# A change to a kernel

A Trainium2 kernel in raw Bass. Each change is traced through the code before it is run; then its result is given, and at the end why.

## The inputs

From the reference program:

~~~python
D_MODEL = 1024
BATCH = 1
SEQ = 512
DEPTH = 1
MLA_HEADS = 8
MLA_NOPE = 64
MLA_ROPE = 32
MLA_V = 64
MLA_QK = MLA_NOPE + MLA_ROPE
MLA_Q_RANK = 384
MLA_KV_RANK = 256
ROPE_THETA = 10000.0
NSA_HEADS = 8
NSA_KV_HEADS = 2
NSA_GROUP = NSA_HEADS // NSA_KV_HEADS
NSA_HEAD_DIM = 64
N_BRANCH = 3
CMP_BLOCK = 32
CMP_STRIDE = 16
CMP_HIDDEN = 128
SEL_BLOCK = 64
SEL_TOP_N = 16
WINDOW = 512
FORCE_SCORE = 1e4
REL_BUCKETS = 32
REL_MAX_DIST = 128
D_FF = 4 * D_MODEL
Q_BLOCK = 128
SEL_Q_BLOCK = 64
EPS = 1e-6
MLA_OUT = MLA_HEADS * MLA_V
NSA_OUT = NSA_HEADS * NSA_HEAD_DIM
MIX_WIDTH = MLA_OUT + NSA_OUT
IN_SPLIT_SIZES = (MLA_Q_RANK, MLA_KV_RANK, MLA_ROPE, NSA_HEADS * NSA_HEAD_DIM,
                  2 * N_BRANCH * NSA_KV_HEADS * NSA_HEAD_DIM, N_BRANCH * NSA_HEADS)
D_IN = sum(IN_SPLIT_SIZES)
kernel_name = "hymba_mla_nsa_hybrid_block"
_drawn_inputs = setup_inputs
def setup_inputs(seed: int = 0) -> dict:
    key = jax.random.key(seed)
    ks = jax.random.split(key, 21)
    L = DEPTH
    def nrm(k, shape, scale):
        return jax.random.normal(k, shape, jnp.float32) * scale
    def gain(k, shape):
        return 1.0 + 0.01 * jax.random.normal(k, shape, jnp.float32)
    return {
        "x": nrm(ks[0], (BATCH, SEQ, D_MODEL), 1.0),
        "ln1_g": gain(ks[1], (L, D_MODEL)),
        "w_in": nrm(ks[2], (L, D_MODEL, D_IN), D_MODEL ** -0.5),
        "mla_cq_norm_g": gain(ks[3], (L, MLA_Q_RANK)),
        "mla_ckv_norm_g": gain(ks[4], (L, MLA_KV_RANK)),
        "mla_w_uq": nrm(ks[5], (L, MLA_Q_RANK, MLA_HEADS * MLA_QK), MLA_Q_RANK ** -0.5),
        "mla_w_ukv": nrm(ks[6], (L, MLA_KV_RANK, MLA_HEADS * (MLA_NOPE + MLA_V)), MLA_KV_RANK ** -0.5),
        "mla_q_gain": gain(ks[7], (L, MLA_QK)),
        "mla_k_gain": gain(ks[8], (L, MLA_QK)),
        "nsa_q_gain": gain(ks[9], (L, NSA_HEAD_DIM)),
        "nsa_k_gain": gain(ks[10], (L, N_BRANCH, NSA_HEAD_DIM)),
        "nsa_cmp_pe": nrm(ks[11], (L, 2, CMP_BLOCK, NSA_HEAD_DIM), 0.1),
        "nsa_cmp_w1": nrm(ks[12], (L, 2, CMP_BLOCK * NSA_HEAD_DIM, CMP_HIDDEN), (CMP_BLOCK * NSA_HEAD_DIM) ** -0.5),
        "nsa_cmp_w2": nrm(ks[13], (L, 2, CMP_HIDDEN, NSA_HEAD_DIM), CMP_HIDDEN ** -0.5),
        "rel_bias": nrm(ks[14], (REL_BUCKETS, NSA_HEADS), 0.5),
        "grp_norm_mla": gain(ks[15], (L, MLA_OUT)),
        "grp_norm_nsa": gain(ks[16], (L, NSA_OUT)),
        "w_o": nrm(ks[17], (L, MIX_WIDTH, D_MODEL), MIX_WIDTH ** -0.5),
        "ln2_g": gain(ks[18], (L, D_MODEL)),
        "w_up": nrm(ks[19], (L, D_MODEL, D_FF), D_MODEL ** -0.5),
        "w_down": nrm(ks[20], (L, D_FF, D_MODEL), D_FF ** -0.5),
    }
def setup_inputs(seed=0):
    import zlib
    import numpy as np
    out = dict(_drawn_inputs(seed))
    spreads = {}
    factors = {'ln1_g': 4.749,
     'mla_cq_norm_g': 8.0,
     'mla_ckv_norm_g': 7.623,
     'mla_q_gain': 8.0,
     'mla_k_gain': 8.0,
     'nsa_q_gain': 8.0,
     'nsa_k_gain': 8.0,
     'grp_norm_mla': 8.0,
     'grp_norm_nsa': 8.0,
     'ln2_g': 7.643}
    for name, (base, spread) in spreads.items():
        noise = np.random.default_rng([zlib.crc32(name.encode()), seed]).standard_normal(out[name].shape)
        drawn = base * np.exp(spread * noise) if base else spread * noise
        out[name] = __import__('jax').numpy.asarray(drawn.astype(out[name].dtype))
    for name, factor in factors.items():
        out[name] = (out[name] * factor).astype(out[name].dtype)
    return out
~~~

## The kernel

This version passes the check below. Parts that the changes do not touch are left out, as marked.

~~~python
from contextlib import ExitStack
import concourse.bass as bass
import numpy as np
from concourse import mybir
F32 = mybir.dt.float32
F32R = mybir.dt.float32r
ALU = mybir.AluOpType
ACT = mybir.ActivationFunctionType
AX = mybir.AxisListType
P = 128
D_MODEL, SEQ, D_FF = 1024, 512, 4096
NT = SEQ // P
KD = D_MODEL // P
HEADS = 8
NOPE, ROPE, QK, VD = 64, 32, 96, 64
Q_RANK, KV_RANK = 384, 256
# ... lines 17 to 20 left out
BUCKETS, MAX_DIST = 32, 128
# ... lines 22 to 25 left out
IN_BLOCKS = {
    "cq": [(0, Q_RANK)],
    "ckv": [(Q_RANK, KV_RANK + ROPE)],
    "nq": [(Q_RANK + KV_RANK + ROPE, HEADS * HD)],
    "nkv": [(_KV + 256, 512)],
# ... lines 31 to 38 stand in the diff
        out.extend((what, i, width, split) for i in range(first, count))
    add("cq", 4, 2 * BLOCK_COLS["cq"])
    add("ckv", 4, 2 * BLOCK_COLS["ckv"])
# ... lines 42 to 44 left out
    add("nq", 4, 2 * BLOCK_COLS["nq"], first=2)
    add("nkv", 4, 2 * BLOCK_COLS["nkv"])
    add("cmp", 4, 2 * BLOCK_COLS["cmp"])
# ... lines 48 to 64 stand in the diff
FAR_LEAST = CMP_STRIDE * (NC - 1) + CMP_BLOCK - 1
VEC = NEAR + FAR
class Signal:
    def __init__(self, nc, ctx, name, known, step=1):
        self.sem = ctx.enter_context(nc.semaphore(name))
        self.name, self.known, self.step, self.count = name, known, step, 0
    def mark(self, key=0):
        self.count += self.step
        self.known[self.name, key] = self.count
        return self.sem, self.step
    def at(self, key=0):
        return self.sem, self.known.get((self.name, key), self.step)
UNITS = [("mla", t, h) for t in range(NT) for h in range(HEADS)]
# ... lines 78 to 98 left out
STARTED = 4
# ... lines 100 to 112 left out
PAIR_QUERIES = {26: 3, N_MLA + 11: 2, N_MLA + 23: 1, N_MLA + 34: 0}
DENSE = [("cq", t) for t in range(NT)] + [("ckv", t) for t in range(NT)]
DENSE += [("uq", t, c) for t in range(NT) for c in range(2)]
# ... lines 116 to 134 stand in the diff
ROW_SPLITS = {3: (13, 14, 15, 16), 5: (17,), 7: (18, 19)}
UNIT_SPLITS = {2: (20,), 3: (21,)}
# ... lines 137 to 169 left out
def four_of(n):
    last = [k for k in range(n + 1) if out_of(k) == out_of(n)][-4:]
# ... lines 172 to 177 left out
for _kind, _ in OUTS:
# ... lines 179 to 191 left out
CONST_COLS = _at
def build(nc, a, out, known):
    with ExitStack() as ctx:
        base = (nc.sbuf_base + 63) // 64 * 64
        top = [base]
        def place(name, cols, dt=F32, at=None, parts=P):
            off = top[0] if at is None else at
            if at is None:
                top[0] += cols * 4
            assert off + cols * 4 <= nc.sbuf_usable_end, (name, off)
            return nc.alloc_sbuf_tensor_at(name, [parts, cols], dt, offset=off)[:, :]
        def psum(name):
            return ctx.enter_context(nc.psum_tensor(name, [P, 512], F32))[:, :]
        def signal(name, step=1):
            return Signal(nc, ctx, name, known, step)
        x_pad = place("x", NT * (D_MODEL + 4)).rearrange("p (t d) -> p t d", t=NT)
        x, x_eps, x_square = x_pad[:, :, 0:D_MODEL], x_pad[:, :, D_MODEL:D_MODEL + 1], x_pad[:, :, 0:D_MODEL + 1]
        raw = place("raw", RAW * 1024).rearrange("p (s n) -> p s n", s=RAW)
        w_hi = place("w_hi", RING * 1024, F32R).rearrange("p (s n) -> p s n", s=RING)
        w_lo = place("w_lo", RING * 1024, F32R).rearrange("p (s n) -> p s n", s=RING)
        act_hi = place("act_hi", KD * SEQ, F32R).rearrange("p (k s) -> p k s", k=KD)
        act_lo = place("act_lo", KD * SEQ, F32R).rearrange("p (k s) -> p k s", k=KD)
        r_mla = top[0]
# ... lines 215 to 225 left out
        r_work = top[0]
# ... lines 227 to 236 left out
        consts = place("consts", CONST_COLS)
# ... lines 238 to 247 left out
        onehot = place("onehot", VEC, at=r_mk + 2560, parts=33)
# ... lines 249 to 277 left out
        pt_more = place("pt_more", 4 * 512, at=base + 6144).rearrange("p (b n) -> p b n", b=4)
        pt_x = place("pt_x", 4 * 512, at=base + 2 * 4112).rearrange("p (b n) -> p b n", b=4)
# ... lines 280 to 289 stand in the diff
            if n == APART:
# ... lines 291 to 296 stand in the diff
        def group_gains(n):
            i = PIECES[n][1]
# ... lines 299 to 317 left out
        D, T, S, O = banks[0:2], banks[2:4], banks[4:6], banks[6:8]
        TD = T + D
        x_in = [signal(f"x_in{t}", 16) for t in range(NT)]
        x_back, x_rest = signal("x_back", 16), signal("x_rest", 16)
        raw_in = [signal(f"raw_in{s}", 16) for s in range(RAW)]
        ident_in = signal("ident_in", 16)
        consts_in, gain1_in, gainc_in = signal("consts_in", 16), signal("gain1_in", 16), signal("gainc_in", 16)
# ... lines 325 to 370 stand in the diff
            places = 8 if paired(out_of(n)) else 4
            i = n % places
# ... lines 373 to 392 left out
        def _(sp):
            def load_x(t):
                sp.dma_start(x[:, t, :], a["x"][t * P:(t + 1) * P, :]).then_inc(*x_in[t].mark())
            sp.dma_start(gain_row, a["gain_ln1"]).then_inc(*gain1_in.mark())
            for n, (what, i, width, split) in enumerate(PIECES):
                if n < NT:
# ... lines 399 to 405 stand in the diff
                        sp.dma_start(x[:, t, :], a["x"][t * P:(t + 1) * P, :]).then_inc(*x_back.mark(t))
                if n == PIECE_AT["wo", 5]:
                    sp.wait_ge(*mixed.at(LAST_OF[OUTS.index(("win", 3))]))
                    for t in range(2, NT):
                        sp.dma_start(x[:, t, :], a["x"][t * P:(t + 1) * P, :]).then_inc(*x_rest.mark(t))
                if n == 3:
# ... lines 412 to 428 stand in the diff
            pool.memset(x_eps, (D_MODEL * EPS) ** 0.5).then_inc(*pool_step.mark("eps"))
            pool.memset(consts[0:33, CONST_AT["rel"][0]:CONST_AT["rel"][0] + 8], MASKED).then_inc(*pool_step.mark("rel0"))
            pool.wait_ge(*pool_step.at("rel0"))
            pool.dma_start(const("rel", 32), a["rel_bias"]).then_inc(*onehot_in.mark("rel"))
            def rsqrt(key, out_, in_, width, after=None):
                pool.tensor_scalar(in_, in_, 1.0 / width, EPS, ALU.mult, ALU.add).then_inc(*pool_step.mark(("ms", key)))
# ... lines 435 to 441 left out
            pool.dma_start(onehot, a["onehot"]).then_inc(*onehot_in.mark("table"))
            pool.wait_ge(*consts_in.at())
            pool.tensor_scalar(const("g_q"), const("g_q"), -float(QK) ** -0.5, 1.0, ALU.mult, ALU.mult).then_inc(*pool_step.mark("gq"))
            pool.tensor_scalar(const("g_nq"), const("g_nq"), -float(HD) ** -0.5, 1.0, ALU.mult, ALU.mult).then_inc(*pool_step.mark("gnq"))
# ... lines 446 to 504 left out
            pool.memset(k_cmp, 0.0).then_inc(*pool_step.mark("zeros"))
# ... lines 506 to 509 left out
            def mix_row_of(g, t):
# ... lines 511 to 519 left out
                src = o_mla[:, t, :] if g == 0 else o_nsa[:, t % 2, :]
                pool.tensor_scalar(mix_row[:, i % 2, :], src, rs_mix[:, at:at + 1], 1.0, ALU.mult, ALU.mult).then_inc(*mix_done.mark((g, t)))
# ... lines 522 to 535 left out
            mix_row_of(1, 1)
            ln2_rsqrt(2)
# ... lines 538 to 543 stand in the diff
            def split_hi(n):
                width, hi = PIECES[n][2], halves_of(n)[0]
                act.wait_ge(*raw_in[n % RAW].at(n))
                if n == APART:
                    act.wait_ge(*mix_done.at((0, NT - 1)))
                elif SPLIT_AT[n] >= RING:
                    act.wait_ge(*used_by(SPLITS[SPLIT_AT[n] - RING]))
# ... lines 551 to 556 left out
                ins.then_inc(*hi_done.mark(n))
            def after(group):
                for n in SPLIT_AFTER.get(group, ()):
                    split_hi(n)
            def to_hi(key, dst, cols, width):
                act.wait_ge(*turned.at(key))
                src = TD[bank_of("T", key)][:, 0:cols * width].rearrange("p (k s) -> p k s", k=cols)
                if key[0] == "mix":
                    src = backwards(src)
                act.activation(dst, src, ACT.Copy).then_inc(*turn_hi.mark(key))
# ... lines 567 to 600 left out
            def latent_hi(name, t):
                lo, n = (0, 3) if name == "cq" else (3, 2)
# ... lines 603 to 761 left out
            last = len(UNITS)
# ... lines 763 to 803 left out
            to_hi(("mix", 1, 0), act_hi[:, 4:8, 0:P], 4, P)
            ln_his(1, [1])
            after(("wo", 1, 0, 0))
# ... lines 807 to 825 stand in the diff
                width, (hi, lo) = PIECES[n][2], halves_of(n)
                dve.wait_ge(*hi_done.at(n))
                if PIECES[n][0] == "wo":
                    for j, gain in enumerate(group_gains(n)):
                        cols = slice(512 * j, 512 * j + 512)
# ... lines 831 to 835 left out
                ins.then_inc(*lo_done.mark(n))
            def after(group):
                for n in SPLIT_AFTER.get(group, ()):
                    split_lo(n)
            def to_lo(key, dst, hi, cols):
                dve.wait_ge(*turn_hi.at(key))
                src = TD[bank_of("T", key)][:, 0:cols * P].rearrange("p (k s) -> p k s", k=cols)
                if key[0] == "mix":
                    src = backwards(src)
                dve.tensor_tensor(dst, src, hi.bitcast(F32), ALU.subtract).then_inc(*turn_lo.mark(key))
            def ln1_rows(t):
                dve.wait_ge(*rsqrt_done.at(("ln1", t)))
                for half in range(2):
                    cols = slice(512 * half, 512 * half + 512)
# ... lines 850 to 853 left out
                    dve.scalar_tensor_tensor(ln_row[:, t % 2, cols], x[:, t, cols], rs_ln[:, t:t + 1], D[half],
                                             ALU.mult, ALU.mult).then_inc(*scaled.mark(("ln1", t, half)))
# ... lines 856 to 872 left out
            def vec_out_of(j):
                lo, hi = 512 * j, min(512 * (j + 1), VEC)
                dve.wait_ge(*turned.at("vec"))
                dve.tensor_copy(bias_vec[:, lo:hi], TD[bank_of("T", ("vec", j))][32 * j:32 * j + 8, 0:hi - lo]).then_inc(*dve_step.mark(f"vec{j}"))
            def latent_row(name, t):
                lo, hi, c = (0, Q_RANK, t) if name == "cq" else (Q_RANK, Q_RANK + KV_RANK, NT + t)
# ... lines 879 to 986 left out
                dve.tensor_copy(pt_of(n)[:, 0:nk], TD[bank_of("T", ("p", n))][:, 0:nk]).then_inc(*dve_pt.mark(n))
# ... lines 988 to 1182 left out
                    dve.tensor_copy(gates, TD[bank_of("T", "gates")][:, 0:NT * 24].rearrange("p (t n) -> p t n", t=NT)).then_inc(*dve_step.mark("gates"))
# ... lines 1184 to 1186 left out
                    dve.tensor_copy(bias_c[:, :, g, :], TD[bank_of("T", ("bc", g))].rearrange("p (t n) -> p t n", t=NT)).then_inc(*dve_step.mark(("bc", g)))
            def residual(g, t, c):
# ... lines 1189 to 1195 left out
                xs = x[:, t, 512 * c:512 * c + 512]
                dve.tensor_tensor(xs, D[bank_of("D", ("wo", g, t, c))], xs, ALU.add).then_inc(*x2_done.mark((g, t, c)))
            last = len(UNITS)
            for n in range(last + 9):
# ... lines 1200 to 1204 left out
                if n - 2 >= N_MLA and n - 2 < last and UNITS[n - 2][0] == "cmp":
                    t, m = UNITS[n - 2][1], out_of(n - 2)
                    dve.wait_ge(*probs.at(n - 2))
                    dve.tensor_reduce(den[:, 8 * (m % 4):8 * (m % 4) + 8], p_buf[:, (n - 2) % 2, 0:256].rearrange("p (h c) -> p h c", h=HEADS),
                                      AX.X, ALU.add).then_inc(*dve_step.mark(("den", t)))
# ... lines 1210 to 1236 left out
            dve.tensor_scalar(mix_row[:, 1, :], o_nsa[:, 0, :], rs_mix[:, NT:NT + 1], None, ALU.mult).then_inc(*mixed_last.mark())
# ... lines 1238 to 1241 left out
            after(("wo", 1, 0, 0))
            residual(1, 0, 1)
# ... lines 1244 to 1275 stand in the diff
            def take(kind, key, freed_by):
                users = bank_users[kind]
                if len(users) >= 2:
                    sig, k = users[-2]
                    pe.wait_ge(*sig.at(k))
# ... lines 1281 to 1292 stand in the diff
                return halves_of(n)
            def used(ins, what, i):
                ins.then_inc(*piece_used.mark(PIECE_AT[what, i]))
            def turn(key, tiles, freed_by, kind="T", step=P):
# ... lines 1297 to 1312 left out
            def project(block_, t, pieces=range(4)):
# ... lines 1314 to 1317 left out
                dst = D[known["bank", "D", key]][:, 0:n]
# ... lines 1319 to 1328 left out
            def expand(name, t, c):
                k0, kn, w = (0, 3, 4 * QK) if name == "uq" else (3, 2, 4 * (NOPE + VD))
                key = (name, t, c)
                dst = take("D", key, (copied, key))[:, 0:w]
# ... lines 1333 to 1345 left out
            def latent_part(name, i, t):
                n = BLOCK_COLS[name]
                dst = latent_bank(t)[:, 0:n]
# ... lines 1349 to 1543 left out
            def compress(u):
                if u == 0:
                    pe.wait_ge(*copied.at(("cmp", NT - 1)))
# ... lines 1547 to 1564 left out
            def project_out(g, t, c, j):
# ... lines 1566 to 1569 left out
                dst = D[known["bank", "D", key]]
# ... lines 1571 to 1575 left out
                                (h[:, k * 512:(k + 1) * 512], l[:, k * 512:(k + 1) * 512]), j == 0 and k == 0, j == 1 and k == 1)
                if j:
# ... lines 1578 to 1586 stand in the diff
                    pe.matmul(dst, h[:, ws], act_lo[:, k, cols], start=False, stop=False)
                    ins = pe.matmul(dst, l[:, ws], act_hi[:, k, cols], start=False, stop=k == KD - 1)
                return ins
            last = len(UNITS)
            for n in range(last + 10):
# ... lines 1592 to 1621 left out
                for t in (3, 2):
                    if n - N_MLA == LN2_AT[t][2]:
# ... lines 1624 to 1683 stand in the diff
    large = np.log(np.maximum(n, 1).astype(np.float32) / np.float32(exact)) / np.float32(np.log(MAX_DIST / exact))
    large = np.minimum(exact + (large * np.float32(BUCKETS - exact)).astype(np.int32), BUCKETS - 1)
    return np.where(n < exact, n, large)
def shape_constants():
    p = np.arange(P)
    mask = np.where(SEQ - 1 - p[:, None] - np.arange(SEQ)[None, :] >= 0, 0.0, MASKED).astype(np.float32)
    half = ROPE // 2
# ... lines 1691 to 1695 left out
    onehot = np.zeros((BUCKETS + 1, VEC), np.float32)
    onehot[t5_bucket(dist), np.arange(VEC)] = -1.0
    onehot[:, dist < 0] = 0.0
    onehot[BUCKETS, dist < 0] = 1.0
    return np.eye(P, dtype=np.float32), mask, rope.reshape(P, -1), onehot
def kernel(**inputs):
    import concourse.bacc as bacc
    from concourse.bass_utils import run_bass_kernel_spmd
    v = {k: np.asarray(x) for k, x in inputs.items()}
# ... lines 1705 to 1712 stand in the diff
        elif what in ("uq", "ukv"):
            part = v["mla_w_" + what][0][i * P:(i + 1) * P]
        elif what == "w1":
            part = chunks(v["nsa_cmp_w1"][0, i // 2, 8 * P * (i % 2):8 * P * (i % 2 + 1)])
# ... lines 1717 to 1729 stand in the diff
    g_grp = np.concatenate([v["grp_norm_mla"].reshape(-1), v["grp_norm_nsa"].reshape(-1)]).reshape(-1, P).T
    consts = np.concatenate([ident, mask, rope, rows(v["mla_q_gain"]), rows(v["mla_k_gain"]), rows(v["nsa_q_gain"]),
# ... lines 1732 to 1738 stand in the diff
    arrays = {k: np.ascontiguousarray(x) for k, x in arrays.items()}
    known = {}
    for _ in range(2):
        nc = bacc.Bacc("TRN2", target_bir_lowering=False, num_devices=1)
        ins = {k: nc.dram_tensor(k, x.shape, mybir.dt.from_np(x.dtype), kind="ExternalInput").ap() for k, x in arrays.items()}
# ... lines 1744 to 1747 left out
~~~

## The check

Each version is built for the chip and then run in the instruction-level simulator with its race detector on. The run must end, and the outputs must be finite and agree with the reference within bounds. A version can fail by a data race, a semaphore race, a deadlock, NaN or inf, wrong values, a read of memory that it has not written, or a refusal by the build. The simulator fills memory that was never written with NaN and refuses most reads of bytes that still belong to an earlier tile.

## Change 1, to the kernel above

~~~diff
--- before.py
+++ after.py
@@ -31,8 +31,19 @@
     "cmp": [(_KV, 256), (_KV + 768, 24)],
 }
 BLOCK_COLS = {b: sum(n for _, n in cols) for b, cols in IN_BLOCKS.items()}
-UP_HALF = D_FF // P // 2
+N_UP = D_FF // P
 RAW, RING = 3, 5
+STEPS = N_UP // 4
+JOBS = [(m, i) for i in range(STEPS) for m in ("m2", "m5", "m1")]
+JOBS += [(m, i) for i in range(STEPS) for m in (("m3", "m4", "m6", "m7") if i else ("m3", "m6", "m7", "m4"))]
+JOB_AT = {job: d for d, job in enumerate(JOBS)}
+FACTOR = {"m1": ((0, 0), (1, 1)), "m2": ((1, 1), (1, 0)), "m5": ((0, 1), (0, 0)), "m3": ((0, 0), None),
+          "m4": ((1, 1), None), "m6": ((1, 0), (0, 0)), "m7": ((0, 1), (1, 1))}
+DIFFS = [job for job in JOBS if FACTOR[job[0]][1]]
+SUMS = {"m3": (1, 3), "m4": (2, 0), "m6": (0, 1), "m7": (2, 3)}
+SUM_JOBS = JOBS[3 * STEPS:]
+MORE, S_RING, S_TMP = 4, 8, 3
+FIRST_UP = N_UP - RING
 def weight_pieces():
     out = []
     def add(what, count, width, split=True, first=0):
@@ -48,17 +59,20 @@
     add("wo", 3, 1024)
     add("w1", 4, 1024, False)
     add("wo", 8, 1024, first=3)
-    for half in range(2):
-        add(("up", half), UP_HALF, 1024)
-        for c in range(2):
-            add(("down", half, c), UP_HALF // 2, 1024)
+    add("up", N_UP, 1024)
+    for i in range(STEPS):
+        out.extend(("quad", (q, i), 1024, False) for q in (0, 3))
+    out.extend(("sum", job, 1024, False) for job in JOBS[3 * STEPS:])
     return out
 PIECES = weight_pieces()
 PIECE_AT = {(what, i): n for n, (what, i, _, _) in enumerate(PIECES)}
 X_AGAIN = PIECE_AT["w1", 3]
-APART = PIECE_AT[("up", 0), 0]
+APART = PIECE_AT["up", 0]
 SPLIT_AT = {n: m for m, n in enumerate(n for n, p in enumerate(PIECES) if p[3] and n != APART)}
 SPLITS = list(SPLIT_AT)
+N_WEIGHTS = PIECE_AT["quad", (0, 0)]
+COPY_FROM = PIECE_AT["cmp", 0]
+Y_ORDER = [(0, 1), (1, 1), (2, 0), (3, 0), (2, 1), (3, 1), (0, 0), (1, 0)]
 TAP = CMP_STRIDE + SEQ + CMP_STRIDE
 NEAR = 640
 FAR = SEQ + SEQ - CMP_STRIDE
@@ -116,19 +130,15 @@
 DENSE += [("ukv", t, c) for t in range(NT) for c in range(2)]
 DENSE += [("nkv", t) for t in range(NT)] + [("cmp", t) for t in range(NT)]
 DENSE += [("wo", *job) for job in WO_JOBS]
-for _h in range(2):
-    DENSE += [("up", _h, f) for f in range(UP_HALF)]
-    DENSE += [("down", _h, c, i) for c in range(2) for i in range(UP_HALF // 2)]
+DENSE += [("up", f) for f in range(N_UP)]
 def last_user(piece):
     what, i, _, _ = PIECES[piece]
     if what in ("uq", "ukv"):
         return (what, NT - 1, 1)
     if what == "wo":
         return ("wo", i // 4, WO_LAST[i // 4], i // 2 % 2)
-    if what[0] == "up":
-        return (*what, i)
-    if what[0] == "down":
-        return (*what, i)
+    if what == "up":
+        return (what, i)
     return (what, NT - 1)
 SPLIT_AFTER, SPLIT_AT_UNIT = {}, {}
 BY_NAME = 22
@@ -280,10 +290,12 @@
         pt_mk = place("pt_mk", 4 * 512, at=r_mk).rearrange("p (b n) -> p b n", b=4)
         pt_mv = place("pt_mv", 2 * 512, at=r_mv).rearrange("p (b n) -> p b n", b=2)
         z_buf = place("z_buf", 3 * 2 * 2 * N_CMP, at=r_mask + SEQ * 4).rearrange("p (a b n) -> p a b n", a=3, b=2)
-        a_hi = place("a_hi", UP_HALF * SEQ, F32R, at=r_mla).rearrange("p (f s) -> p f s", f=UP_HALF)
-        a_lo = place("a_lo", UP_HALF * SEQ, F32R, at=r_mla + UP_HALF * SEQ * 4).rearrange("p (f s) -> p f s", f=UP_HALF)
-        relu_b = place("relu_b", 2 * 512, at=r_work).rearrange("p (b n) -> p b n", b=2)
-        sq_b = place("sq_b", 2 * 512, at=r_work + 4096).rearrange("p (b n) -> p b n", b=2)
+        a_all = place("a_all", N_UP * SEQ, at=r_mla).rearrange("p (f s) -> p f s", f=N_UP)
+        r_down = r_mla + N_UP * SEQ * 4
+        s_hi = place("s_hi", S_RING * 512, F32R, at=r_down).rearrange("p (b j s) -> p b j s", b=S_RING, j=2)
+        s_lo = place("s_lo", S_RING * 512, F32R, at=r_down + S_RING * 2048).rearrange("p (b j s) -> p b j s", b=S_RING, j=2)
+        s_tmp = place("s_tmp", S_TMP * 512, at=r_down + S_RING * 4096).rearrange("p (b j s) -> p b j s", b=S_TMP, j=2)
+        w_diff = place("w_diff", 1024, at=r_down + S_RING * 4096 + S_TMP * 2048)
         apart_hi = place("apart_hi", 1024, F32R, at=r_mla)
         apart_lo = place("apart_lo", 1024, F32R, at=r_mla + 4096)
         def halves_of(n):
@@ -291,6 +303,20 @@
                 return apart_hi, apart_lo
             m = SPLIT_AT[n] % RING
             return w_hi[:, m, :], w_lo[:, m, :]
+        def job_halves(d):
+            if d >= RING + MORE:
+                return job_halves(d - RING - MORE)
+            if d < RING:
+                return halves_of(PIECE_AT["up", FIRST_UP + d])
+            cols = slice(2 * (d - RING), 2 * (d - RING) + 2)
+            return [h[:, cols, :].rearrange("p k s -> p (k s)") for h in (act_hi, act_lo)]
+        def quadrant(of, i):
+            rows, k = of
+            return a_all[:, 4 * i + 2 * k:4 * i + 2 * k + 2, 2 * P * rows:2 * P * rows + 2 * P]
+        def factor(d):
+            m, i = JOBS[d]
+            one, other = FACTOR[m]
+            return s_tmp[:, DIFFS.index((m, i)) % S_TMP, :, :] if other else quadrant(one, i)
         def const(name, parts=P):
             at, n = CONST_AT[name]
             return consts[0:parts, at:at + n]
@@ -325,46 +351,63 @@
         onehot_in, vec_out = signal("onehot_in", 16), signal("vec_out", 16)
         bias_in, biasc_in = signal("bias_in", 16), signal("biasc_in", 16)
         gain2_in, y_out = signal("gain2_in", 16), signal("y_out", 16)
+        sum_copied, sum_added = [signal(f"sum_copied{b}", 16) for b in range(4)], [signal(f"sum_added{b}", 16) for b in range(2)]
         hi_done, lo_done = signal("hi_done"), signal("lo_done")
         piece_used, taps_used = signal("piece_used"), signal("taps_used")
         dense_done, turned = signal("dense_done"), signal("turned")
         scores, mixed = signal("scores"), signal("mixed")
         pair_hi, pair_lo = signal("pair_hi"), signal("pair_lo")
         squares, copied, turn_hi = signal("squares"), signal("copied"), signal("turn_hi")
-        probs, relu_done, a_hi_done = signal("probs"), signal("relu_done"), signal("a_hi_done")
+        probs, relu_done, factor_hi = signal("probs"), signal("relu_done"), signal("factor_hi")
         act_pt, exp_small = signal("act_pt"), signal("exp_small")
         ot_copied = signal("ot_copied")
         summed, scaled, turn_lo = signal("summed"), signal("scaled"), signal("turn_lo")
         lows, dve_pt, o_used = signal("lows"), signal("dve_pt"), signal("o_used")
         mixed_last = signal("mixed_last")
-        dve_step, x2_done, sq_done, a_lo_done = signal("dve_step"), signal("x2_done"), signal("sq_done"), signal("a_lo_done")
+        dve_step, x2_done, sq_done, factor_lo = signal("dve_step"), signal("x2_done"), signal("sq_done"), signal("factor_lo")
+        part_in, factor_diff, job_used = signal("part_in"), signal("factor_diff"), signal("job_used")
         y_done = signal("y_done")
         rsqrt_done, pool_step, roped = signal("rsqrt_done"), signal("pool_step"), signal("roped")
         mix_done = signal("mix_done")
         vec_dram = nc.dram_tensor("bias_by_distance", [HEADS, VEC], F32, kind="Internal").ap()
+        sums_dram = nc.dram_tensor("down_sums", [len(SUM_JOBS), P, 1024], F32, kind="Internal").ap()
         def bank_of(kind, key):
             return known.get(("bank", kind, key), 0)
+        def job_piece(d):
+            m, i = JOBS[d]
+            return PIECE_AT["quad", (0 if m == "m2" else 3, i)] if m in ("m2", "m5") else PIECE_AT["sum", JOBS[d]]
         def raw_free(n):
             what, i, _, split = PIECES[n]
             if split:
                 return lo_done.at(n)
+            if what == "quad":
+                return lo_done.at((("m2" if i[0] == 0 else "m5"), i[1]))
+            if what == "sum":
+                return lo_done.at(i)
             return turned.at(("hid", i // 2)) if i % 2 else taps_used.at(n)
         def used_by(n):
             what, i, _, _ = PIECES[n]
             last = {"uq": Q_RANK // P, "ukv": KV_RANK // P, "wo": 2}.get(what, 4)
-            if what[0] == "up":
-                return dense_done.at((*what, i))
-            if what[0] == "down":
-                return mixed.at((*what, NT - 1)) if i == UP_HALF // 2 - 1 else piece_used.at(n)
+            if what == "up":
+                return dense_done.at((what, i))
             if i % last < last - 1:
                 return piece_used.at(n)
             return dense_done.at(last_user(n))
-        def up_bank(half, f):
-            return ((S + O) if half == 0 else (D + T))[f % 4]
+        def up_bank(f):
+            return (S + O)[f % 4]
+        def job_bank(m, t):
+            return {"m2": D, "m6": D, "m5": T, "m4": T, "m1": S, "m7": S, "m3": O}[m][t]
+        def job_free(d):
+            m, i = JOBS[d]
+            return mixed.at((m, 1)) if i == STEPS - 1 else job_used.at(d)
+        def job_slot_free(d):
+            if d < RING:
+                return dense_done.at(("up", FIRST_UP + d))
+            if d < RING + MORE:
+                return dense_done.at(("up", N_UP - 1))
+            return job_free(d - RING - MORE)
         def latent_bank(t):
             return (S + O)[t]
-        def down_banks(half, c):
-            return (D + T) if (half + c) % 2 == 0 else (S + O)
         def pt_home(n):
             if n < 2 * HEADS:
                 return "buf", n % 2
@@ -399,7 +442,21 @@
                     load_x(n)
                 if n >= RAW:
                     sp.wait_ge(*raw_free(n - RAW))
-                sp.dma_start(raw[:, n % RAW, 0:width], a["weights"][n, :, 0:width]).then_inc(*raw_in[n % RAW].mark(n))
+                if what == "quad" and n + 1 - RAW >= PIECE_AT["quad", (0, 0)]:
+                    j = PIECES[n - RAW]
+                    if j[0] == "quad":
+                        sp.wait_ge(*dve_step.at(("w_diff", j[1][1])))
+                if what == "sum" and PIECES[n - RAW][0] == "quad":
+                    sp.wait_ge(*dve_step.at(("w_diff", PIECES[n - RAW][1][1])))
+                if what == "sum":
+                    k = SUM_JOBS.index(i)
+                    sp.wait_ge(*sum_added[k % 2].at(k))
+                source = a["weights"][n, :, 0:width] if n < N_WEIGHTS else a["w_down"][i[0], i[1]] if what == "quad" else sums_dram[k]
+                sp.dma_start(raw[:, n % RAW, 0:width], source).then_inc(*raw_in[n % RAW].mark(n))
+                if COPY_FROM <= n < COPY_FROM + len(SUM_JOBS):
+                    k = n - COPY_FROM
+                    m, step = SUM_JOBS[k]
+                    sp.dma_start(sums_dram[k], a["w_down"][SUMS[m][0], step]).then_inc(*sum_copied[k // 8].mark(k))
                 if n == X_AGAIN:
                     sp.wait_ge(*turned.at(("orow", "mla", NT - 1)))
                     for t in range(2):
@@ -412,17 +469,16 @@
                     sp.dma_start(gain_c, a["gain_c"]).then_inc(*gainc_in.mark())
                 if n == 4:
                     sp.dma_start(consts[:, P:CONST_LOADED], a["consts"][:, P:]).then_inc(*consts_in.mark())
-            for t in range(NT):
-                for c in range(2):
-                    lo = c * 512
-                    if (t, c) == (NT - 1, 1):
-                        sp.wait_ge(*y_done.at((t, "half")))
-                        sp.dma_start(out[t * P:(t + 1) * P, lo:lo + 256], x[:, t, lo:lo + 256]).then_inc(*y_out.mark((t, "half")))
-                        lo += 256
-                    sp.wait_ge(*y_done.at((t, c)))
-                    sp.dma_start(out[t * P:(t + 1) * P, lo:(c + 1) * 512],
-                                 x[:, t, lo:(c + 1) * 512]).then_inc(*y_out.mark((t, c)))
-            sp.wait_ge(*y_out.at((NT - 1, 1)))
+            for t, c in Y_ORDER:
+                lo = c * 512
+                if (t, c) == Y_ORDER[-1]:
+                    sp.wait_ge(*y_done.at((t, "half")))
+                    sp.dma_start(out[t * P:(t + 1) * P, lo:lo + 256], x[:, t, lo:lo + 256]).then_inc(*y_out.mark((t, "half")))
+                    lo += 256
+                sp.wait_ge(*y_done.at((t, c)))
+                sp.dma_start(out[t * P:(t + 1) * P, lo:(c + 1) * 512],
+                             x[:, t, lo:(c + 1) * 512]).then_inc(*y_out.mark((t, c)))
+            sp.wait_ge(*y_out.at(Y_ORDER[-1]))
         @block.gpsimd
         def _(pool):
             pool.memset(half_neg, -0.5).then_inc(*pool_step.mark("half"))
@@ -538,6 +594,25 @@
             ln2_rsqrt(1)
             mix_row_of(1, 0)
             ln2_rsqrt(0)
+            def add_sum(k):
+                m, step = SUM_JOBS[k]
+                pool.wait_ge(*sum_copied[k // 8].at(8 * (k // 8) + 7))
+                if k >= 2:
+                    pool.wait_ge(*sum_added[k % 2].at(k - 2))
+                pool.dma_start(sums_dram[k], a["w_down"][SUMS[m][1], step], accum_op=ALU.add,
+                               max_dma_last_dim=4096).then_inc(*sum_added[k % 2].mark(k))
+            def factor_of(job):
+                m, i = job
+                e = DIFFS.index(job)
+                pool.wait_ge(*sq_done.at(4 * i + 3))
+                if e >= S_TMP:
+                    pool.wait_ge(*factor_lo.at(DIFFS[e - S_TMP]))
+                one, other = FACTOR[m]
+                pool.tensor_tensor(s_tmp[:, e % S_TMP, :, :], quadrant(one, i), quadrant(other, i), ALU.subtract).then_inc(*factor_diff.mark(job))
+            for k in range(len(SUM_JOBS)):
+                add_sum(k)
+            for job in DIFFS:
+                factor_of(job)
         @block.scalar
         def _(act):
             act.dma_start(ident, a["consts"][:, 0:P]).then_inc(*ident_in.mark())
@@ -807,19 +882,30 @@
             ln_square(0)
             after(("wo", 1, 0, 1))
             ln_his(0)
-            for half in range(2):
-                for f in range(UP_HALF):
-                    key = ("up", half, f)
-                    act.wait_ge(*dense_done.at(key))
-                    if f >= 2 or half:
-                        act.wait_ge(*sq_done.at((half, f - 2) if f >= 2 else (0, UP_HALF - 2 + f)))
-                    act.activation(relu_b[:, f % 2, :], up_bank(half, f), ACT.Relu).then_inc(*relu_done.mark((half, f)))
-                    after(key)
-                    act.wait_ge(*sq_done.at((half, f)))
-                    act.activation(a_hi[:, f, :], sq_b[:, f % 2, :], ACT.Copy).then_inc(*a_hi_done.mark((half, f)))
-                for c in range(2):
-                    for i in range(UP_HALF // 2):
-                        after(("down", half, c, i))
+            def job_hi(d):
+                m, i = JOBS[d]
+                if d >= S_RING:
+                    act.wait_ge(*job_free(d - S_RING))
+                act.wait_ge(*(factor_diff.at(JOBS[d]) if FACTOR[m][1] else sq_done.at(4 * i + 3)))
+                act.activation(s_hi[:, d % S_RING, :, :], factor(d), ACT.Copy).then_inc(*factor_hi.mark(JOBS[d]))
+                act.wait_ge(*job_slot_free(d))
+                if m == "m1":
+                    act.wait_ge(*dve_step.at(("w_diff", i)))
+                    src = w_diff
+                else:
+                    n = job_piece(d)
+                    act.wait_ge(*raw_in[n % RAW].at(n))
+                    src = raw[:, n % RAW, :]
+                act.activation(job_halves(d)[0], src, ACT.Copy).then_inc(*hi_done.mark(JOBS[d]))
+            for f in range(N_UP):
+                key = ("up", f)
+                act.wait_ge(*dense_done.at(key))
+                act.activation(a_all[:, f, :], up_bank(f), ACT.Relu).then_inc(*relu_done.mark(f))
+                after(key)
+                if f >= FIRST_UP:
+                    job_hi(f - FIRST_UP)
+            for d in range(RING, len(JOBS)):
+                job_hi(d)
         @block.vector
         def _(dve):
             def split_lo(n):
@@ -1244,32 +1330,63 @@
             ln2_rows(0)
             after(("wo", 1, 0, 1))
             ln_lows(0, "ln2")
-            for half in range(2):
-                for f in range(UP_HALF):
-                    dve.wait_ge(*relu_done.at((half, f)))
-                    if f >= 2 or half:
-                        dve.wait_ge(*a_lo_done.at((half, f - 2) if f >= 2 else (0, UP_HALF - 2 + f)))
-                    dve.tensor_tensor(sq_b[:, f % 2, :], relu_b[:, f % 2, :], relu_b[:, f % 2, :], ALU.mult).then_inc(*sq_done.mark((half, f)))
-                    after(("up", half, f))
-                    dve.wait_ge(*a_hi_done.at((half, f)))
-                    dve.tensor_tensor(a_lo[:, f, :], sq_b[:, f % 2, :], a_hi[:, f, :].bitcast(F32), ALU.subtract).then_inc(*a_lo_done.mark((half, f)))
-                for c in range(2):
-                    for i in range(UP_HALF // 2):
-                        after(("down", half, c, i))
-                    for t in range(NT):
-                        xs = x[:, t, 512 * c:512 * c + 512]
-                        if half:
-                            dve.wait_ge(*x2_done.at(("part", c, t)))
-                        if half and c and t == NT - 1:
-                            dve.wait_ge(*mixed.at("last half"))
-                            dve.tensor_tensor(xs, down_banks(half, c)[t], xs, ALU.add).then_inc(*y_done.mark((t, "half")))
-                            dve.wait_ge(*mixed.at(("down", half, c, t)))
-                            dve.wait_ge(*y_done.at((t, "half")))
-                            dve.tensor_tensor(xs[:, 256:512], S[0][:, 0:256], xs[:, 256:512], ALU.add).then_inc(*y_done.mark((t, c)))
-                            continue
-                        dve.wait_ge(*mixed.at(("down", half, c, t)))
-                        done = y_done.mark((t, c)) if half else x2_done.mark(("part", c, t))
-                        dve.tensor_tensor(xs, down_banks(half, c)[t], xs, ALU.add).then_inc(*done)
+            def job_lo(d):
+                m, i = JOBS[d]
+                if m == "m5":
+                    for q in (0, 3):
+                        n = PIECE_AT["quad", (q, i)]
+                        dve.wait_ge(*raw_in[n % RAW].at(n))
+                    if i:
+                        dve.wait_ge(*lo_done.at(("m1", i - 1)))
+                    n = PIECE_AT["quad", (0, i)]
+                    dve.tensor_tensor(w_diff, raw[:, n % RAW, :], raw[:, (n + 1) % RAW, :], ALU.subtract).then_inc(*dve_step.mark(("w_diff", i)))
+                dve.wait_ge(*factor_hi.at(JOBS[d]))
+                dve.tensor_tensor(s_lo[:, d % S_RING, :, :], factor(d), s_hi[:, d % S_RING, :, :].bitcast(F32), ALU.subtract).then_inc(*factor_lo.mark(JOBS[d]))
+                hi, lo = job_halves(d)
+                dve.wait_ge(*hi_done.at(JOBS[d]))
+                src = w_diff if m == "m1" else raw[:, job_piece(d) % RAW, :]
+                dve.tensor_tensor(lo, src, hi.bitcast(F32), ALU.subtract).then_inc(*lo_done.mark(JOBS[d]))
+            def product_in(m, t, tile, c, op, before=None, last=False):
+                dve.wait_ge(*mixed.at((m, t)))
+                if before:
+                    dve.wait_ge(*part_in.at((before, tile, c)))
+                xs = x[:, tile, 512 * c:512 * c + 512]
+                done = y_done.mark((tile, c)) if last else part_in.mark((m, tile, c))
+                dve.tensor_tensor(xs, xs, job_bank(m, t), op).then_inc(*done)
+            for f in range(N_UP):
+                dve.wait_ge(*relu_done.at(f))
+                dve.tensor_tensor(a_all[:, f, :], a_all[:, f, :], a_all[:, f, :], ALU.mult).then_inc(*sq_done.mark(f))
+                after(("up", f))
+                if f >= FIRST_UP:
+                    job_lo(f - FIRST_UP)
+            for d in range(RING, len(JOBS)):
+                if d - S_RING == JOB_AT["m2", STEPS - 1]:
+                    for t in range(2):
+                        product_in("m2", t, 2 + t, 0, ALU.subtract)
+                if d - S_RING == JOB_AT["m5", STEPS - 1]:
+                    for t in range(2):
+                        product_in("m5", t, t, 1, ALU.add)
+                        product_in("m5", t, t, 0, ALU.subtract)
+                if d - S_RING == JOB_AT["m1", STEPS - 1]:
+                    for t in range(2):
+                        product_in("m1", t, 2 + t, 1, ALU.add)
+                job_lo(d)
+            for t in range(2):
+                product_in("m3", t, t, 1, ALU.add, "m5", last=True)
+                product_in("m3", t, 2 + t, 1, ALU.add, "m1")
+            for t in range(2):
+                product_in("m4", t, 2 + t, 0, ALU.add, "m2", last=True)
+                product_in("m4", t, t, 0, ALU.add, "m5")
+            for t in range(2):
+                product_in("m6", t, 2 + t, 1, ALU.add, "m3", last=True)
+            product_in("m7", 0, 0, 0, ALU.add, "m4", last=True)
+            xs = x[:, 1, 0:512]
+            dve.wait_ge(*mixed.at("last half"))
+            dve.wait_ge(*part_in.at(("m4", 1, 0)))
+            dve.tensor_tensor(xs, xs, job_bank("m7", 1), ALU.add).then_inc(*y_done.mark((1, "half")))
+            dve.wait_ge(*mixed.at(("m7", 1)))
+            dve.wait_ge(*y_done.at((1, "half")))
+            dve.tensor_tensor(xs[:, 256:512], xs[:, 256:512], O[0][:, 0:256], ALU.add).then_inc(*y_done.mark((1, 0)))
         @block.tensor
         def _(pe):
             bank_users = {"D": [], "T": []}
@@ -1281,12 +1398,12 @@
                 known["bank", kind, key] = len(users) % 2
                 users.append((sig_key := freed_by))
                 return (D if kind == "D" else T)[(len(users) - 1) % 2]
-            def three(dst, act_cols, n, w_cols, start, stop):
+            def three(dst, act_cols, n, w_cols, start, stop, onto=False):
                 a_h, a_l = act_cols
                 w_h, w_l = w_cols
-                pe.matmul(dst, a_h, w_h, start=start, stop=False)
-                pe.matmul(dst, a_h, w_l, start=False, stop=False)
-                return pe.matmul(dst, a_l, w_h, start=False, stop=stop)
+                pe.matmul(dst, a_h, w_h, start=start, stop=False, skip_group_check=onto)
+                pe.matmul(dst, a_h, w_l, start=False, stop=False, skip_group_check=onto)
+                return pe.matmul(dst, a_l, w_h, start=False, stop=stop, skip_group_check=onto)
             def piece(what, i):
                 n = PIECE_AT[what, i]
                 pe.wait_ge(*lo_done.at(n))
@@ -1578,9 +1695,9 @@
                     ins.then_inc(*dense_done.mark(key))
                 elif t == WO_LAST[g]:
                     used(ins, "wo", i)
-            def up(half, f, cols, ks=range(KD)):
-                dst = up_bank(half, f)[:, cols]
-                h, l = piece(("up", half), f)
+            def up(f, cols, ks=range(KD)):
+                dst = up_bank(f)[:, cols]
+                h, l = piece("up", f)
                 for k in ks:
                     ws = slice(k * P, (k + 1) * P)
                     pe.matmul(dst, h[:, ws], act_hi[:, k, cols], start=k == 0, stop=False)
@@ -1624,60 +1741,66 @@
                         turn_ln("ln2", t, kind="D")
                 if n == last + 6:
                     pe.wait_ge(*turn_lo.at(("ln2", 2, 1)))
-                    up(0, 0, slice(2 * P, SEQ))
-                    up(0, 1, slice(2 * P, SEQ), range(KD // 2))
+                    up(0, slice(2 * P, SEQ))
+                    up(1, slice(2 * P, SEQ), range(KD // 2))
             turn_ln("ln2", 1)
             turn_mix(1, 0)
-            up(0, 1, slice(2 * P, SEQ), range(KD // 2, KD))
+            up(1, slice(2 * P, SEQ), range(KD // 2, KD))
             for c in range(2):
                 for j in range(2):
                     project_out(1, 0, c, j)
             pe.wait_ge(*turn_lo.at(("ln2", 1, 1)))
-            up(0, 0, slice(P, 2 * P))
-            up(0, 1, slice(P, 2 * P))
-            up(0, 2, slice(P, SEQ))
+            up(0, slice(P, 2 * P))
+            up(1, slice(P, 2 * P))
+            up(2, slice(P, SEQ))
             turn_ln("ln2", 0)
-            up(0, 3, slice(P, SEQ))
+            up(3, slice(P, SEQ))
             pe.wait_ge(*turn_lo.at(("ln2", 0, 1)))
             for f in range(STARTED):
-                up(0, f, slice(0, P)).then_inc(*dense_done.mark(("up", 0, f)))
-            for half in range(2):
-                for f in range(0 if half else STARTED, UP_HALF):
-                    if f >= 4:
-                        pe.wait_ge(*relu_done.at((half, f - 4)))
-                    elif half:
-                        pe.wait_ge(*x2_done.at(("part", 0, f)))
-                    up(half, f, slice(0, SEQ)).then_inc(*dense_done.mark(("up", half, f)))
-                for c in range(2):
-                    for i in range(UP_HALF // 2):
-                        h, l = piece(("down", half, c), i)
-                        for t in range(NT):
-                            dst = down_banks(half, c)[t]
-                            if i == 0 and (half or c):
-                                if c == 1:
-                                    pe.wait_ge(*relu_done.at((half, UP_HALF - 4 + t)))
-                                else:
-                                    pe.wait_ge(*x2_done.at(("part", 1, t)))
-                            if half and c and i == UP_HALF // 2 - 1 and t == NT - 1:
-                                pe.wait_ge(*y_done.at((0, 0)))
-                                for lo, bank in ((0, dst), (256, S[0])):
-                                    for j in range(2):
-                                        f = 2 * i + j
-                                        ws = slice(j * 512 + lo, j * 512 + lo + 256)
-                                        ins = three(bank[:, 0:256], (a_hi[:, f, t * P:(t + 1) * P], a_lo[:, f, t * P:(t + 1) * P]), 256,
-                                                    (h[:, ws], l[:, ws]), bool(lo) and j == 0, j == 1)
-                                    ins.then_inc(*mixed.mark(("down", half, c, t) if lo else "last half"))
-                                continue
+                up(f, slice(0, P)).then_inc(*dense_done.mark(("up", f)))
+            for f in range(STARTED, N_UP):
+                pe.wait_ge(*relu_done.at(f - 4))
+                up(f, slice(0, SEQ)).then_inc(*dense_done.mark(("up", f)))
+            def job(d):
+                m, i = JOBS[d]
+                pe.wait_ge(*factor_lo.at(JOBS[d]))
+                pe.wait_ge(*lo_done.at(JOBS[d]))
+                h, l = job_halves(d)
+                opens = i == 0 and m not in ("m6", "m7")
+                closes, onto = i == STEPS - 1, m in ("m6", "m7")
+                for t in range(2):
+                    dst = job_bank(m, t)
+                    if i == 0:
+                        if m == "m1":
+                            pe.wait_ge(*relu_done.at(N_UP - 4 + t))
+                        if m == "m3":
+                            pe.wait_ge(*relu_done.at(N_UP - 2 + t))
+                        if m == "m6":
+                            pe.wait_ge(*part_in.at(("m2", 2 + t, 0)))
+                        if m == "m7":
+                            pe.wait_ge(*part_in.at(("m1", 2 + t, 1)))
+                        if m == "m4":
+                            pe.wait_ge(*part_in.at(("m5", t, 0)))
+                    rows = slice(t * P, (t + 1) * P)
+                    if (m, i, t) == ("m7", STEPS - 1, 1):
+                        pe.wait_ge(*part_in.at(("m3", 2, 1)))
+                        for lo, bank in ((0, dst), (256, O[0])):
                             for j in range(2):
-                                f = 2 * i + j
-                                if t == 0:
-                                    pe.wait_ge(*a_lo_done.at((half, f)))
-                                ins = three(dst, (a_hi[:, f, t * P:(t + 1) * P], a_lo[:, f, t * P:(t + 1) * P]), 512,
-                                            (h[:, j * 512:(j + 1) * 512], l[:, j * 512:(j + 1) * 512]), f == 0, f == UP_HALF - 1)
-                            if i == UP_HALF // 2 - 1:
-                                ins.then_inc(*mixed.mark(("down", half, c, t)))
-                            elif t == NT - 1:
-                                used(ins, ("down", half, c), i)
+                                ws = slice(512 * j + lo, 512 * j + lo + 256)
+                                ins = three(bank[:, 0:256], (s_hi[:, d % S_RING, j, rows], s_lo[:, d % S_RING, j, rows]), 256,
+                                            (h[:, ws], l[:, ws]), bool(lo) and j == 0, j == 1, not lo)
+                            ins.then_inc(*mixed.mark((m, t) if lo else "last half"))
+                        continue
+                    for j in range(2):
+                        ws = slice(512 * j, 512 * j + 512)
+                        ins = three(dst, (s_hi[:, d % S_RING, j, rows], s_lo[:, d % S_RING, j, rows]), 512,
+                                    (h[:, ws], l[:, ws]), opens and j == 0, closes and j == 1, onto)
+                    if i == STEPS - 1:
+                        ins.then_inc(*mixed.mark((m, t)))
+                    elif t == 1:
+                        ins.then_inc(*job_used.mark(d))
+            for d in range(len(JOBS)):
+                job(d)
 def t5_bucket(dist):
     n = np.maximum(dist, 0)
     exact = BUCKETS // 2
@@ -1705,8 +1828,8 @@
     rows = lambda *gs: np.ascontiguousarray(np.broadcast_to(np.concatenate([g.reshape(-1) for g in gs])[None, :], (P, sum(g.size for g in gs))))
     chunks = lambda w: w.reshape(-1, P, w.shape[1]).transpose(1, 0, 2)
     w_in, w_up, w_down, w_o = v["w_in"][0], v["w_up"][0], v["w_down"][0], v["w_o"][0]
-    weights = np.zeros((len(PIECES), P, 1024), np.float32)
-    for n, (what, i, width, _) in enumerate(PIECES):
+    weights = np.zeros((N_WEIGHTS, P, 1024), np.float32)
+    for n, (what, i, width, _) in enumerate(PIECES[:N_WEIGHTS]):
         if what in IN_BLOCKS:
             block = np.concatenate([w_in[:, lo:lo + m] for lo, m in IN_BLOCKS[what]], axis=1)
             part = chunks(block[2 * i * P:2 * (i + 1) * P])
@@ -1717,13 +1840,10 @@
         elif what == "wo":
             k, c = 4 * (i // 4) + 2 * (i % 2), i // 2 % 2
             part = chunks(w_o[k * P:(k + 2) * P, 512 * c:512 * (c + 1)])
-        elif what[0] == "up":
-            f = what[1] * UP_HALF + i
-            part = chunks(w_up[:, f * P:(f + 1) * P])
         else:
-            f = what[1] * UP_HALF + 2 * i
-            part = chunks(w_down[f * P:(f + 2) * P, 512 * what[2]:512 * (what[2] + 1)])
+            part = chunks(w_up[:, i * P:(i + 1) * P])
         weights[n, :, 0:width] = part.reshape(P, width)
+    down = w_down.reshape(STEPS, 2, 2, P, 2, 512).transpose(1, 4, 0, 3, 2, 5).reshape(4, STEPS, P, 1024)
     ident, mask, rope, onehot = shape_constants()
     pe = v["nsa_cmp_pe"][0].reshape(2, CMP_BLOCK // 2, P).transpose(2, 0, 1).reshape(P, -1)
     w2 = v["nsa_cmp_w2"][0].transpose(1, 0, 2).reshape(P, -1)
@@ -1732,7 +1852,7 @@
                              rows(v["nsa_k_gain"]), pe, w2, g_grp], axis=1)
     assert consts.shape[1] == CONST_LOADED
     arrays = {
-        "x": v["x"][0], "weights": weights, "consts": consts, "onehot": onehot, "rel_bias": v["rel_bias"],
+        "x": v["x"][0], "weights": weights, "w_down": down, "consts": consts, "onehot": onehot, "rel_bias": v["rel_bias"],
         "gain_ln1": v["ln1_g"].reshape(1, -1), "gain_c": rows(v["mla_cq_norm_g"], v["mla_ckv_norm_g"]),
         "gain_ln2": rows(v["ln2_g"]),
     }
~~~

### Trace

1. Hunks in order.
- Constants: `UP_HALF` goes. `N_UP`=32, `STEPS`=8, `JOBS` (24+32=56), `FACTOR`, `SUMS`, `SUM_JOBS` (32), `MORE`=4, `S_RING`=8, `S_TMP`=3, `FIRST_UP`=27 come in.
- Pieces: 32 "up", 16 "quad", 32 "sum"; the last two kinds are unsplit.
- `DENSE`, `last_user`: "up" keys only.
- SBUF: `a_all`, `s_hi`, `s_lo`, `s_tmp`, `w_diff`; helpers `job_halves`, `quadrant`, `factor`.
- Signals: `sum_copied[4]`, `sum_added[2]`, `factor_hi/lo/diff`, `part_in`, `job_used`; DRAM `sums_dram`; bank and release helpers.
- SP: quad and sum loads, DRAM copies, new output order. Pool: accumulating DMAs, factor differences. ACT and DVE: `job_hi`, `job_lo`, `product_in`. PE: `onto`, `up(f)`, `job(d)`.
- Host: `w_down` in quadrants.

2. Is the algebra right? `down` goes to (k, c, step, p, j, n), so q=2k+c: B0=B00, B1=B01, B2=B10, B3=B11. `quadrant` gives A[rows][k]. m2=(A11-A10)B00, m5=(A01-A00)B11, m1=(A00-A11)(B00-B11), m3=A00(B01+B11), m4=A11(B10+B00), m6=(A10-A00)(B00+B01), m7=(A01-A11)(B10+B11).
C00 = m1+m7+m4-m5 = A00B00+A01B10. C01 = m3+m5 = A00B01+A01B11. C10 = m4-m2 = A10B00+A11B10. C11 = m1+m2+m3+m6 = A10B01+A11B11.
The code gives tile t, c=0: subtract m5, add m4, add bank S (m1+m7). Tile 2+t, c=1: add m1, m3, then bank D (m2+m6). All four agree.

3. Are accumulation flags right where m6 and m7 go onto closed groups? m2 opens D with start at i=0, j=0; m6 has `opens` False, so every m6 matmul is start=False. The Trainium skill's PSUM page says such a matmul adds where the written bit is set and that VectorE reads do not alter bits. No other start touches D or S between. The group check is told off by `skip_group_check=onto`.
The last m7 tile puts columns 0:256 into S[1] with start=False and columns 256:512 of step 7 into O[0] with start at j=0. Steps 0 to 6 of the upper half remain in S[1][256:512]. DVE adds the whole of S[1], then O[0][:,0:256] to `xs[:, 256:512]`. The sum is complete.

4. Do PE writes meet DVE or ACT reads in a bank? `up_bank(f)` is `(S + O)[f % 4]`: f=28,29 use S, f=30,31 use O. m1 waits `relu_done.at(N_UP - 4 + t)` and m3 `N_UP - 2 + t`, matching. m6 waits `part_in(m2, 2+t, 0)`, m7 `part_in(m1, 2+t, 1)`, m4 `part_in(m5, t, 0)`, the second of the two m5 reads. O[0] is restarted only after `part_in.at(("m3", 2, 1))`, again the second read. D and T first see m2 and m5 after all ups, the last of which sit behind `turn_lo(("ln2", 0, 1))`; DVE gives that after the last residuals. Closed.

5. Weight slots. d=0..4 take the ring slots of ups 27..31 after that up's `dense_done`; five consecutive splits mod 5 are distinct. d=5..8 take act_hi/act_lo k pairs after up 31; 4 pairs × 1024 columns fit KD=8. d=9 reuses d=0's slot after `job_free(0)`. d=30 waits job 21, whose last-step form is `mixed(("m2", 1))`. `job_used` is marked at t==1 for i<7 only, and `job_free` uses `mixed` for i=7. Both halves are F32R tensors written by ACT and DVE.

6. Raw slots, with quad base B. B+3 waits for piece B: `lo_done(("m2", 0))` and `w_diff` 0. Does w_diff need B+3? It needs B and B+1, both earlier. B+2 follows `lo_done` of up 31. The sums at B+16..B+18 release quads B+13..B+15 with the w_diff wait too. Later sums wait `lo_done` of the sum three back, which DVE grants without PE. w_diff rewrite waits `lo_done(("m1", i-1))`, which follows `hi_done` and thus ACT's read.

7. Is `sums_dram` ordered? SP copies at pieces COPY_FROM..+31: 4 cmp + 3 wo + 4 w1 + 5 wo + ups 0..15, 32 in all. Pool waits for a group's full 128, so no partial count is trusted. Each `sum_added` has one DMA in flight because of the `k - 2` wait, so SP's wait for k cannot be met by another DMA. The DMA page says accumulation belongs to GpSimd and that an accumulate must wait for the earlier write's semaphore; both hold.

8. Could the queues deadlock? Pool does all 32 sums before factors. The last copy follows the load of up 15, which frees when up 12 is split; neither needs a factor. ACT first needs a factor at f=27 (job 0), and that needs only `sq_done(3)`. Job 2 (ACT at f=29) needs w_diff 0, made by DVE at f=28. Job 4 at f=31 needs B+3, freed by jobs 0 and 1.
Late: PE job 25 (m6, 0) waits part m2, which DVE does before `job_lo(29)`. ACT's job 28 needs s slot 20 and weight slot 19, both finished by PE without any part. DVE's m5 and m1 parts precede jobs 30 and 31, needing only PE jobs 22 and 23. PE job 26 then proceeds. No cycle.
The hidden construction of `SPLIT_AFTER` decides where ups are split; the printed release rule puts up i behind up i-5.

9. Ring data. `s_hi` d waits `job_free(d - 8)`; `s_lo` follows through `factor_hi`. `s_tmp` e waits `factor_lo(e-3)`, after both readers. a_all f=0..3 overlays apart_hi/lo (8 KiB), but ACT writes a_all[0] only after `dense_done(("up", 0))`. Squaring is in place over the identical pattern. `factor` reads follow `sq_done(4 * i + 3)`.

10. Space: 16448+12288+20480+20480+16384+16384 = 102464 to r_mla; a_all 65536 gives 168000; s_hi 16384, s_lo 16384, s_tmp 6144, w_diff 4096 give 211008 above base. The SBUF page's 208 KiB is 212992, leaving 1984 bytes, if base brings no extra reserve. It fits on that figure; the exact base is not printed.
Does this region bury live data? Its first writer is Pool behind `sq_done(3)`, which implies up 3 complete and hence all turns and rows finished. Later reads touch only x, raw, w rings, act and the new buffers.

11. Output chain: each repeated x add but the last waits its predecessor's `part_in` (m3 after m5 or m1, m4 after m2 or m5, m6 after m3, m7 after m4); the last waits `y_done.at((1, "half"))`. `y_done` marks come in `Y_ORDER`: (0,1),(1,1),(2,0),(3,0),(2,1),(3,1),(0,0),(1,"half"),(1,0). Operands are legal: each `product_in` has one PSUM input, and Pool touches SBUF and DRAM only.

12. No fault was found. The riskiest new access is m6/m7 accumulating onto banks DVE has just read, closed by the `part_in` waits at i == 0. Residual risk is the tight space total, the builder's view of the new keywords, and hidden split tables. The forecast is a pass.

Verdict before the run: it passes the check (chance of passing: 82 in 100).

### Result

The version passed the check. It also gave the right result on a Trainium2 chip.

## Why change 1 passed

A near version failed with a semaphore race:

~~~text
SemaphoreRace: Pool (I-775) waits for semaphore $119 sum_copied >= 320, which can be met by SP (I-234) (incremented it to 320) and also by SP (I-234) (incremented it to 320), SP (I-237) (incremented it to 336), SP (I-240) (incremented it to 352), SP (I-243) (incremented it to 368), SP (I-246) (incremented it to 384), SP (I-249) (incremented it to 400), SP (I-252) (incremented it to 416), SP (I-255) (incremented it to 432), SP (I-258) (incremented it to 448), SP (I-270) (incremented it to 512): on hardware the wait may pass after either.
~~~

From that version to this one (the hunks that bear on the fault; 4 others are left out):

~~~diff
--- before.py
+++ after.py
@@ -352,5 +352,5 @@
         bias_in, biasc_in = signal("bias_in", 16), signal("biasc_in", 16)
         gain2_in, y_out = signal("gain2_in", 16), signal("y_out", 16)
-        sum_copied, sum_added = signal("sum_copied", 16), [signal(f"sum_added{b}", 16) for b in range(2)]
+        sum_copied, sum_added = [signal(f"sum_copied{b}", 16) for b in range(4)], [signal(f"sum_added{b}", 16) for b in range(2)]
         hi_done, lo_done = signal("hi_done"), signal("lo_done")
         piece_used, taps_used = signal("piece_used"), signal("taps_used")
@@ -457,5 +457,5 @@
                     k = n - COPY_FROM
                     m, step = SUM_JOBS[k]
-                    sp.dma_start(sums_dram[k], a["w_down"][SUMS[m][0], step]).then_inc(*sum_copied.mark(k))
+                    sp.dma_start(sums_dram[k], a["w_down"][SUMS[m][0], step]).then_inc(*sum_copied[k // 8].mark(k))
                 if n == X_AGAIN:
                     sp.wait_ge(*turned.at(("orow", "mla", NT - 1)))
@@ -597,5 +597,5 @@
             def add_sum(k):
                 m, step = SUM_JOBS[k]
-                pool.wait_ge(*sum_copied.at(k))
+                pool.wait_ge(*sum_copied[k // 8].at(8 * (k // 8) + 7))
                 if k >= 2:
                     pool.wait_ge(*sum_added[k % 2].at(k - 2))
~~~

The passing version could most easily have broken where Pool accumulates into `sums_dram[k]` after SP's copies, several of which can be in flight on SP's queue. SP marks `sum_copied[k // 8].mark(k)`, and Pool waits `sum_copied[k // 8].at(8 * (k // 8) + 7)`. That is 8 × 16 = 128, everything the group's semaphore ever receives, so only all eight landed copies can meet it.

The near version had one `sum_copied` and waited `sum_copied.at(k)`. The message's 320 is 20 × 16, the copy for k=19. It lists I-234, which reaches 320, and later SP copies up to I-270 at 512. The message names these pairs itself.

The deciding rule is in the message and on the DMA skill page: a DMA's increment of 16 is up to 16 engine completions, and two DMAs in flight on one semaphore can fill each other's count. Pool could then have accumulated onto a block whose plain copy had not fully landed. That near version on a chip: not run.

`sum_added` stays safe with intermediate waits, because Pool waits for `at(k - 2)` before it issues the next DMA on the same semaphore. SP's wait therefore has one possible source.

The trace in hindsight. The forecast was right. Step 7 decided it: Pool waits for the group's full 128, and 4+3+4+5+16 = 32 copies recounts.

Step 6 is false in "which DVE grants without PE": `job_lo` waits for `hi_done`, and ACT marks that only after `job_slot_free(d)`, which for a sum job (d from 24) is `job_free(d - 9)`, a count that PE gives.

Step 8 is false at one index: "puts up i behind up i-5". `SPLIT_AT` leaves out `APART`, so up 5 is behind wo 7; the rule holds from i=6.

Step 10 is false for `a_all`: "Its first writer is Pool behind `sq_done(3)`". That region is first written by ACT's Relu after `dense_done(("up", 0))`, which PE gives only after waiting for `turn_lo(("ln2", 0, 1))`.

Steps 4, 8 and 10 leaned on left-out lines. The pass settles, for the build and simulator, the tight space total, the `skip_group_check` keyword and the hidden split tables.

To carry over. When a change lets several DMAs in flight count on one semaphore, check that every increment a wait does not count is ordered after that wait, or after the increments that the wait counts.
